# A change to a kernel

A Trainium2 kernel in raw Bass. Each change is traced through the code before it is run; then its result is given, and at the end why.

## The inputs

From the reference program:

~~~python
D_MODEL = 1024
BATCH = 1
SEQ = 256
DEPTH = 2
GRID_W = 64
CTX_LEN = 256
HEAD_DIM = 64
ROPE_THETA = 10000.0
NORM_EPS = 1e-6
NEG_INF = -1e30
SWA_HEADS = 8
SWA_KV_HEADS = 2
WINDOW = 128
BLOCK = 128
RWKV_HEADS = 8
RWKV_WIDTH = RWKV_HEADS * HEAD_DIM
DECAY_LORA = 64
AAA_LORA = 64
GATE_LORA = 128
RWKV_GN_EPS = 64e-5
DIFF_HEADS = 4
DIFF_V_DIM = 2 * HEAD_DIM
DIFF_SUBLN_EPS = 1e-5
N_BRANCHES = 3
D_FF = 2816
N_EXPERTS = 8
TOP_K = 2
D_FF_EXPERT = 3584
MOE_BLOCK = 128
N_DENSE = (DEPTH + 1) // 2
N_MOE = DEPTH // 2
SWA_Q = SWA_HEADS * HEAD_DIM
SWA_KV = SWA_KV_HEADS * HEAD_DIM
RWKV_SPLITS = (RWKV_WIDTH, RWKV_WIDTH, RWKV_WIDTH, DECAY_LORA, DECAY_LORA, AAA_LORA, AAA_LORA, GATE_LORA)
RWKV_COLS = 3 * RWKV_WIDTH + 2 * DECAY_LORA + 2 * AAA_LORA + GATE_LORA
DIFF_QK = DIFF_HEADS * 2 * HEAD_DIM
DIFF_V = DIFF_HEADS * DIFF_V_DIM
IN_SPLITS = (SWA_Q, SWA_KV, SWA_KV, RWKV_COLS, DIFF_QK, DIFF_QK, DIFF_V, N_BRANCHES * D_MODEL)
~~~

The reference program's inputs, by name, type and shape:

~~~text
x: float32 [1, 256, 1024]
c: float32 [1, 1024]
ctx: float32 [1, 256, 1024]
c_ctx: float32 [1024]
ada_w: float32 [2, 1024, 6144]
ada_b: float32 [2, 6144]
pre_mix_g: float32 [2, 1024]
post_mix_g: float32 [2, 1024]
pre_ffn_g: float32 [2, 1024]
post_ffn_g: float32 [2, 1024]
w_in: float32 [2, 1024, 7296]
swa_sink: float32 [2, 8]
rwkv_mu_prev: float32 [2, 1920]
rwkv_mu_next: float32 [2, 1920]
rwkv_w0: float32 [2, 2, 512]
rwkv_w_up: float32 [2, 2, 64, 512]
rwkv_a0: float32 [2, 2, 512]
rwkv_a_up: float32 [2, 2, 64, 512]
rwkv_g_up: float32 [2, 128, 512]
rwkv_k_k: float32 [2, 512]
rwkv_k_a: float32 [2, 512]
rwkv_r_k: float32 [2, 8, 64]
rwkv_lnx_g: float32 [2, 512]
rwkv_lnx_b: float32 [2, 512]
diff_lambda: float32 [2, 4, 64]
diff_subln_g: float32 [2, 128]
proj_swa: float32 [2, 512, 1024]
proj_rwkv: float32 [2, 512, 1024]
proj_diff: float32 [2, 512, 1024]
w_out: float32 [2, 1024, 1024]
ffn_w_gate: float32 [1, 1024, 2816]
ffn_w_up: float32 [1, 1024, 2816]
ffn_w_down: float32 [1, 2816, 1024]
router_w: float32 [1, 1024, 8]
moe_w_gate: float32 [1, 8, 1024, 3584]
moe_w_up: float32 [1, 8, 1024, 3584]
moe_w_down: float32 [1, 8, 3584, 1024]
~~~

## The kernel

This version passes the check below. Parts that the changes do not touch are left out, as marked.

~~~python
import math
from contextlib import ExitStack
import numpy as np
import concourse.bass as bass
from concourse import mybir
D = 1024
T = 512
SEQ = 256
KT = D // 128
HD = 64
CH = 64
NCH = T // CH
# ... lines 13 to 32 left out
VEC_L = _at
def tables():
# ... lines 35 to 73 left out
TAB_W = _at
# ... lines 75 to 77 left out
        self.banks, self.full, self.free = banks, full, free
# ... lines 79 to 94 left out
class Stream:
    def __init__(self, chunks, sems, slots):
# ... lines 97 to 99 left out
        for n, parts in enumerate(chunks):
# ... lines 101 to 111 left out
class Seen:
    def __init__(self):
        self.n = {}
    def __call__(self, sem, k=1):
        self.n[sem.name] = self.n.get(sem.name, 0) + k
        return self.n[sem.name]
def trunk(nc, io, out, dbg=None, stop=None):
# ... lines 119 to 124 left out
    with ctx:
        def sb(name, shape, dt=f32):
            return ctx.enter_context(nc.sbuf_tensor(name, shape, dt))
        def sem(name):
            return ctx.enter_context(nc.semaphore(name))
        HT = sb("HT", [128, KT, T])
# ... lines 131 to 133 left out
        YA = sb("YA", [128, 4, T])
        YB = sb("YB", [128, 4, T])
        YC = sb("YC", [128, 4, T])
        tab = sb("tab", [128, TAB_W])
        vec = sb("vec", [128, 2 * VEC_L + 16])
        rep = sb("rep", [128, 2, 8 + 256])
# ... lines 140 to 152 left out
        ar = sb("ar", [128, AR_W])
        def V(l, name, i=None):
            a, w = VEC[name]
            a += l * VEC_L
            return vec[:, a:a + w] if i is None else vec[:, a + i:a + i + 1]
        def tb(name):
            a, w = TAB[name]
            return tab[:, a:a + w]
        eye, perm, swap, blk, ones = tb("eye"), tb("perm"), tb("swap"), tb("blk"), tb("ones")
        masks = tb("masks").rearrange("p (m d c) -> p m d c", m=10, d=2)
        def area(at, n, w=T):
            return ar[:, at:at + n * w].rearrange("p (n w) -> p n w", n=n)
        Rr, Rk, Rv, Rkk = area(0, 4), area(2048, 4), area(4096, 4), area(6144, 4)
        Ra = ar[:, 8192:12288].rearrange("p (d j t) -> p d j t", d=2, j=4)
        CW = CH + 1
        Rc = ar[:, 12288:12288 + 2 * 4 * NCH * CW].rearrange("p (d j c w) -> p d j c w", d=2, j=4, c=NCH)
        TR0 = 12288 + 2 * 4 * NCH * CW
        HTf = HT[:, :, :].rearrange("p k t -> p (k t)")
        ATf = AT[:, :, :].rearrange("p k t -> p (k t)")
        YBf = YB[:, :, :].rearrange("p j t -> p (j t)")
        tail = [ar[:, TR0 + i * 512:TR0 + i * 512 + 512] for i in range(8)]
# ... lines 174 to 181 stand in the diff
        CC = ar[:, TR0 + 8 * 512:TR0 + 8 * 512 + 8 * CW].rearrange("p (q w) -> p q w", q=8)
        assert TR0 + 8 * 512 + 8 * CW <= AR_W
        tmpT = [HTf[:, i * 512:i * 512 + 512] for i in range(3, 7)] + tail[0:5]
        tmpO = tail[0:2]
        thw, wdin, adin, gdin, sgd = tmpT[4:9]
        sgt = [HTf[:, 0:512], HTf[:, 512:1024]]
        onesw = HTf[:, 1024:1024 + CH]
        rowb = area(0, 2)
        Qs, Qd = area(0, 4), area(2048, 4)
        Ks = area(4096, 2)
        Kd = area(5120, 4)
        Vt = area(7168, 4, 640)
        Pb = ar[:, 9728:9728 + 2048].rearrange("p (i c t) -> p i c t", i=2, c=2)
        PTb = area(11776, 2)
# ... lines 196 to 210 left out
        Psel = ar[:, 17920:18432].rearrange("p (i b t) -> p i b t", i=2, b=2)
        Pw = area(18432, 2, CAP)
        PwT = area(18688, 2, SEQ)
        htm = area(19200, 2, 256)
        Ysb = ar[:, 19712:20736]
        htmp = area(19456, 2)
        banks = [ctx.enter_context(nc.psum_tensor(f"bank{i}", [128, 512], f32))[:, :] for i in range(8)]
        A = Ring(banks[0:3], sem("a_full"), sem("a_free"))
        V_ = Ring(banks[3:6], sem("v_full"), sem("v_free"))
        S = Ring(banks[6:8], sem("s_full"), sem("s_free"))
        A2 = Ring(banks[0:3], sem("a2_full"), sem("a2_free"))
        V2 = Ring(banks[3:6], sem("v2_full"), sem("v2_free"))
        S2 = Ring(banks[6:8], sem("s2_full"), sem("s2_free"))
        flag_ready = sem("flag_ready")
# ... lines 225 to 231 stand in the diff
        at_spilled, at_reloaded = sem("input_spilled"), sem("input_reloaded")
        g_spilled, g_reloaded = sem("recurrence_gate_spilled"), sem("recurrence_gate_reloaded")
        stored = sem("stored")
        silc_ready = sem("silc_ready")
        coef_ready = sem("coef_ready")
        h_ready = sem("h_ready")
        sq_ready = sem("sq_ready")
        at_scaled = sem("at_scaled")
        at_ready = sem("at_ready")
        dve_step = sem("dve_step")
        act_step = sem("act_step")
        to_pe_a = sem("act_to_pe")
        to_pe_v = sem("vector_to_pe")
        to_act = sem("vector_to_act")
        to_dve = sem("act_to_vector")
        lam_in, lam_out = sem("exponent_ready"), sem("exponential_ready")
        to_pool = sem("vector_to_pool")
        p_ready = sem("p_ready")
        m_ready = sem("m_ready")
        es_ready = sem("es_ready")
# ... lines 252 to 254 left out
        def chunk(*parts):
            at, res = 0, []
            for src in parts:
                n = src.shape[1] * src.shape[2]
                res.append((at, src))
# ... lines 260 to 262 left out
        for l in range(2):
            wi = io["w_in"][l]
            for j in range(12):
                chunk(kxn(io["ada_w"][l], slice(512 * j, 512 * j + 512)))
# ... lines 267 to 269 left out
            chunk(small(io["rwkv_w_up"][l].rearrange("d r n -> (d r) n")),
                  small(io["rwkv_a_up"][l].rearrange("d r n -> (d r) n")), small(io["rwkv_g_up"][l]))
# ... lines 272 to 275 left out
            for b, w in enumerate(("proj_swa", "proj_rwkv", "proj_diff")):
                chunk(kxn(wi, slice(C_GATE + D * b, C_GATE + D * b + 512)))
                chunk(kxn(io[w][l], slice(0, D)))
                chunk(kxn(wi, slice(C_GATE + D * b + 512, C_GATE + D * b + D)))
            for j in range(2):
                chunk(kxn(io["w_out"][l], slice(512 * j, 512 * j + 512)))
            if l == 0:
                for j in range(FT // 2):
                    c = slice(256 * j, 256 * j + 256)
                    chunk(kxn(io["ffn_w_gate"][0], c), kxn(io["ffn_w_up"][0], c))
                for j in range(KT):
                    chunk(kxn(io["ffn_w_down"][0], slice(128 * j, 128 * j + 128)))
            else:
                chunk(kxn(io["router_w"][0], slice(0, NE)))
                first_moe = len(chunks)
                for e in range(NE):
                    for j in range(ET // 2):
                        c = slice(256 * j, 256 * j + 256)
                        chunk(kxn(io["moe_w_gate"][0, e], c), kxn(io["moe_w_up"][0, e], c))
                    for j in range(ET // 4):
                        rows = slice(512 * j, 512 * j + 512)
                        chunk(kxn(io["moe_w_down"][0, e, rows, :], slice(0, D)))
        W = Stream(chunks, w_in, WR)
        W2 = Stream(chunks[first_moe:], [sem(f"overflow_weights_in_{i}") for i in range(SLOTS)], WR)
# ... lines 300 to 312 left out
            qbs = range(2 if l else 0, 4)
            return ([("s", u, qb) for u in range(8) for qb in qbs] + [("d", h, qb) for h in range(4) for qb in qbs])
        both = ((0, V_), (1, S))
        marks, pool_n = {}, [0]
        done, built = [False], set()
        def stage(name):
            if stop is not None and name == stop:
                done[0] = True
            if not done[0]:
                built.add(name)
            return not done[0]
        at_spill = nc.dram_tensor("input_spill", (D, T), f32, kind="Internal").ap()
        g_spill = nc.dram_tensor("recurrence_gate_spill", (512, T), f32, kind="Internal").ap()
        spill = nc.dram_tensor("residual_spill", (D, SEQ), f32, kind="Internal").ap()
        block = ctx.enter_context(nc.Block())
# ... lines 328 to 334 stand in the diff
                if l == 0:
# ... lines 336 to 341 stand in the diff
                    for i in range(4):
                        last = pe.transpose(bank[:, 2 * i:2 * i + 2], rowb[0:2, j % 2, 128 * i:128 * i + 128],
                                            eye[0:2, 0:2])
                    last.then_inc(V_.full, 1)
                    V_.done(("turn", l, j))
                for j in range(12):
                    pe.wait_ge(*landed())
                    w = arrive().rearrange("p (k n) -> p k n", k=KT)
                    bank = A.claim()
                    pe.wait_ge(A.free, A.due)
                    for k in range(KT):
                        last = mm(bank[0:2, :], silc[:, k, :], w[:, k, :], k == 0, k == KT - 1)
                    last.then_inc(A.full, 1)
                    A.done()
                    release(A)
                    jobs.append(A.made)
                    if j:
                        turn(j - 1)
                turn(11)
            def squares_sum(l, n, c0, src, wait):
                bank = A.claim()
                pe.wait_ge(A.free, A.due)
                for k in range(n):
                    wait(k)
# ... lines 366 to 387 stand in the diff
                            pe.wait_ge(to_pe_v, seen(to_pe_v))
                            bank = A.claim()
                            pe.wait_ge(A.free, A.due)
                            last = mm(bank, blk, tmpT[m], True, True)
                            last.then_inc(A.full, 1)
                            A.done(("kknorm", l, m))
                pe.wait_ge(*landed())
                up = arrive()[:, 0:3 * 512].rearrange("p (i n) -> p i n", i=3)
                pe.wait_ge(to_pe_a, seen(to_pe_a))
                for d in range(2):
                    for j in range(4):
                        bank = A.claim()
                        pe.wait_ge(A.free, A.due)
                        last = mm(bank, up[64 * d:64 * d + 64, 0, 128 * j:128 * j + 128],
                                  thw[64 * d:64 * d + 64, :], True, True)
                        last.then_inc(A.full, 1)
                        A.done(("decay", l, d, j))
                pe.wait_ge(V_.free, V_.jobs[(("rw", l, 3), 1)])
# ... lines 406 to 421 left out
            def products(ring, terms, d, name=None):
                bank = ring.claim()
                pe.wait_ge(ring.free, ring.due)
                for q in range(4):
                    for n, (lhs, rhs) in enumerate(terms):
# ... lines 427 to 430 left out
            def narrow_products(ring, terms, d, name=None):
                bank = ring.claim()
                pe.wait_ge(ring.free, ring.due)
                for q, h in hq[8 * d:8 * d + 8]:
                    for n, (lhs, rhs) in enumerate(terms):
# ... lines 436 to 446 left out
            def recurrence_step(l, i):
# ... lines 448 to 450 left out
                for d, ring in both:
                    products(ring, [(tr["aa"], tr["ba"])], d)
                for d, ring in both:
                    products(ring, [(tr["ba"], tr["aa"])], d, ("LT", l, i, d))
# ... lines 455 to 461 left out
                A.done(("vt", l, i))
                for d, ring in both:
                    products(ring, [(tr["ka"], tr["aa"])], d, ("MT", l, i, d))
                transposes(tr["ba"])
                transposes(tr["ka"])
                if y:
                    for d, ring in both:
                        narrow_products(ring, [(tr["ba"], ra)], d)
                    for d, ring in both:
                        narrow_products(ring, [(tr["ka"], ra)], d)
                pe.wait_ge(A.free, A.jobs[("vt", l, i)])
                for d, ring in both:
                    pe.wait_ge(ring.free, ring.jobs[("MT", l, i, d)])
                    products(A, [(tr["aa"], tr["S"]), (tr["MT"], tr["vt"])], d, ("G", l, i, d))
                for n in range(5):
# ... lines 477 to 479 left out
                    if n == 1 and i < 4:
# ... lines 481 to 483 left out
                        last = mm(bank, blk, tr["tmp"], True, True)
# ... lines 485 to 491 left out
                for d, ring in both:
                    pe.wait_ge(ring.free, ring.jobs[("XT", l, i, d, 4)])
                    pe.wait_ge(A.free, A.jobs[("G", l, i, d)])
                    narrow_products(A, [(tr["XT"], tr["G"])], d, ("U", l, i, d))
                for d, ring in both:
                    pe.wait_ge(A.free, A.jobs[("U", l, i, d)])
                    if y:
                        narrow_products(ring, [(tr["S"], ra), (tr["U"], tr["RBT"]), (tr["vt"], tr["RKT"])], d)
                for d, ring in both:
                    products(ring, [(tr["bt"], tr["U"]), (tr["kt"], tr["vt"])], d)
            def recurrence_output(l):
                c0 = C0s[l]
                for what in ("mean", "var"):
                    for j in range(4):
# ... lines 506 to 509 left out
                        src = YA[:, j, c0:T] if what == "mean" else tmpO[j % 2][:, c0:T]
                        last = mm(bank[:, c0:T], blk, src, True, True)
                        last.then_inc(ring.full, 1)
                        ring.done(("gn" + what, l, j))
            def rope(l, tiles):
                for n, x in enumerate(tiles):
# ... lines 516 to 520 left out
            def attention_inputs(l):
# ... lines 522 to 525 left out
                feature_major(w8(arrive(), 512), 4, c0, A, ("qs", l))
# ... lines 527 to 529 left out
                feature_major(w, 1, 0, A, ("ks", l))
# ... lines 531 to 540 left out
                feature_major(w8(arrive(), 512), 4, c0, A, ("qd", l))
                release(A)
                pe.wait_ge(*landed())
                feature_major(w8(arrive(), 512), 4, 0, A, ("kd", l))
# ... lines 545 to 565 left out
            def attention(l):
                its = items(l)
                def scores(n):
                    kind, u, qb = its[n]
                    nk = SEQ if qb < 2 else T
                    qc = slice(128 * qb, 128 * qb + 128)
                    for c in range(1 if kind == "s" else 2):
                        h = u % 2 if kind == "s" else c
                        q = Qs[:, u // 2, qc] if kind == "s" else Qd[:, u, qc]
                        k = Ks[:, 0 if u // 4 == h else 1, 0:nk] if kind == "s" else Kd[:, u, 0:nk]
                        bank = S.claim()
                        pe.wait_ge(S.free, S.due)
                        last = mm(bank[:, 0:nk], q[64 * h:64 * h + 64, :], k[64 * h:64 * h + 64, :], True, True)
                        last.then_inc(S.full, 1)
                        S.done(("sc", l, n, c))
                def turn(n):
                    kind, u, qb = its[n]
# ... lines 583 to 587 left out
                    last.then_inc(A.full, 1)
                    A.done(("pt", l, n))
                def values(n):
                    kind, u, qb = its[n]
                    pe.wait_ge(A.free, A.jobs[("pt", l, n)])
                    bank = V_.claim()
                    pe.wait_ge(V_.free, V_.due)
                    nb = 2 if qb < 2 else 4
                    for b in range(nb):
                        if kind == "s":
                            h, g = u % 2, u // 4
                            last = mm(bank[64 * h:64 * h + 64, 0:128], Vt[:, b, 64 * g:64 * g + 64],
                                      PTb[:, n % 2, 128 * b:128 * b + 128], b == 0, b == nb - 1)
                        else:
                            last = mm(bank[:, 0:128], Vt[:, b, 128 + 128 * u:256 + 128 * u],
# ... lines 603 to 611 stand in the diff
                        values(n - 2)
                for j in range(4):
                    pe.wait_ge(to_pe_a, seen(to_pe_a))
                    bank = A.claim()
                    pe.wait_ge(A.free, A.due)
                    last = mm(bank[:, C0s[l]:T], ones, SQd[:, j, C0s[l]:T], True, True)
                    last.then_inc(A.full, 1)
                    A.done()
            def merge(l):
                c0 = C0s[l]
                pe.wait_ge(to_pe_v, seen(to_pe_v))
                for b, y in enumerate((YA, YB, YC)):
                    pe.wait_ge(*landed())
                    g = arrive().rearrange("p (k n) -> p k n", k=KT)
                    pe.wait_ge(*landed())
# ... lines 627 to 640 left out
                        pe.wait_ge(V_.free, V_.due)
                        for k in range(4):
                            last = mm(bank[:, c0:T], p[:, k, 128 * j:128 * j + 128], y[:, k, c0:T], k == 0, k == 3)
                        last.then_inc(V_.full, 1)
                        V_.done(("merge", l, b, j))
                    release(V_)
                    release(V_)
                pe.wait_ge(V_.free, V_.jobs[("merge", l, 2, KT - 1)])
                for j in range(2):
                    pe.wait_ge(*landed())
                    w = arrive().rearrange("p (k n) -> p k n", k=KT)
                    feature_major(w, 4, c0, A, ("wo", l, j), src=MG)
                    release(A)
                squares_sum(l, KT, c0, SQ, lambda k: pe.wait_ge(A.free, A.jobs[(("wo", l, k // 4), k % 4)]))
# ... lines 655 to 661 stand in the diff
                    for i in range(2):
                        for g, ring in enumerate((A, V_)):
# ... lines 664 to 669 stand in the diff
                    release(V_)
                pe.wait_ge(V_.free, V_.jobs[("hid", l, FT - 1)])
                for j in range(KT):
                    pe.wait_ge(*landed())
                    w = arrive()[:, 0:FT * 128].rearrange("p (k n) -> p k n", k=FT)
                    bank = A.claim()
                    pe.wait_ge(A.free, A.due)
                    for k in range(FT):
                        last = mm(bank, w[:, k, :], hid[:, k, :], k == 0, k == FT - 1)
                    last.then_inc(A.full, 1)
                    A.done(("dn", l, j))
                    release(A)
                squares_sum(l, KT, 0, AT, lambda k: pe.wait_ge(A.free, A.jobs[("dn", l, k)]))
            def moe(l):
                pe.wait_ge(at_ready, seen(at_ready, KT))
# ... lines 685 to 715 left out
                experts(0, A, V_, S, W)
                pe.wait_ge(flag_ready, 1)
                crowded = pe.value_load(flag[0:1, 0:1], min_val=0, max_val=1)
                with pe.If(crowded > 0):
                    pe.wait_ge(A.free, A.made)
                    pe.wait_ge(V_.free, V_.made)
                    pe.wait_ge(S.free, S.made)
# ... lines 723 to 733 left out
            def experts(p, A, V_, S, W):
# ... lines 735 to 753 left out
                def combine(e):
                    pe.wait_ge(S.free, S.jobs[("y", p, e)])
# ... lines 756 to 765 left out
                for e in range(NE):
                    pe.wait_ge(V_.free, V_.jobs[("gather", p, e)])
                    for j in range(ET // 2):
                        pe.wait_ge(*W.landed())
                        w = W.arrive().rearrange("p (g k n) -> p g k n", g=2, k=KT)
                        for g, ring in enumerate((A, V_)):
# ... lines 772 to 788 left out
                    for h in range(2):
                        ys.append(S.banks[(S.made + h) % 2])
                        pe.wait_ge(S.free, max(0, S.made + h - 1))
                    for j in range(ET // 4):
                        pe.wait_ge(*W.landed())
                        w = W.arrive().rearrange("p (k n) -> p k n", k=4)
                        for k in range(4):
                            f_ = 4 * j + k
                            for h in range(2):
                                last = mm(ys[h], hidm[:, f_, :], w[:, k, 512 * h:512 * h + 512], f_ == 0, f_ == ET - 1)
                                if f_ == ET - 1:
                                    last.then_inc(S.full, 1)
                                    S.done(("y", p, e))
# ... lines 802 to 804 left out
                        else:
                            W.release(S)
                combine(NE - 1)
            for l in range(2):
# ... lines 809 to 813 left out
                if stage(f"rwstep{l}"):
                    S.start(("steps", l))
                    for i in range(NCH):
                        recurrence_step(l, i)
                    recurrence_output(l)
                if stage(f"attn{l}"):
                    attention_inputs(l)
                    S.start(("scores", l))
                    attention(l)
                if stage(f"merge{l}"):
                    merge(l)
                if stage(f"ffn{l}"):
                    norm(C0s[l])
                    (ffn if l == 0 else moe)(l)
        done[0] = False
        marks.clear()
# ... lines 830 to 836 stand in the diff
                own[s.name] = own.get(s.name, 0) + 1
                ins.then_inc(s, 1)
                if wait:
                    act.wait_ge(s, own[s.name])
            def f(out, in_, func, **k):
                return act.activation(out, in_, func, **k)
            def free(ins, name=None):
                ins.then_inc(A.free, 1)
                if name is not None:
                    marks[name] = A.taken
            a(f(silc[:, :, :].rearrange("p k s -> p (k s)"), vec[:, 2 * VEC_L:2 * VEC_L + 16], ACT.Silu), silc_ready)
            def ada(l):
                for j in range(12):
                    bank = A.take()
                    act.wait_ge(A.full, A.taken)
                    if j >= 2:
                        act.wait_ge(V_.full, V_.jobs[("turn", l, j - 2)])
                    free(f(rowb[0:2, j % 2, :], bank[0:2, :], ACT.Copy))
            def root(c0, n, eps_col, name):
                bank = A.take()
                act.wait_ge(A.full, A.taken)
                free(f(RS[:, 0, c0:T], bank[:, c0:T], ACT.Sqrt, scale=1.0 / n, bias=cvec[:, eps_col:eps_col + 1]), name)
# ... lines 859 to 864 stand in the diff
                    a(f(AT[:, k, c0:T], HT[:, k, c0:T], ACT.Square), sq_ready)
                root(c0, D, 0, ("root", l, which))
                for k in range(KT):
                    for s in range(c0 // SEQ, 2):
                        act.wait_ge(at_scaled, seen(at_scaled))
                        ins = f(AT[:, k, SEQ * s:SEQ * s + SEQ], AT[:, k, SEQ * s:SEQ * s + SEQ], ACT.Identity,
                                bias=mods[:, (0 if which == "mix" else 24) + k, s:s + 1])
                    a(ins, at_ready)
            def recurrence_inputs(l):
                if l:
                    act.wait_ge(spilled, 16)
                for j in range(4):
                    bank = A.take()
                    act.wait_ge(A.full, A.taken)
                    if j:
# ... lines 880 to 882 left out
                act.wait_ge(V_.free, V_.jobs[(("rw", l, 3), 0)])
# ... lines 884 to 898 left out
                act.wait_ge(V_.free, V_.jobs[(("rw", l, 3), 2)])
# ... lines 900 to 917 left out
                    e = CH if d == 0 else 0
                    ins = f(eS[:, i % 2, 1, qs], CC[:, qs, e], ACT.Exp, scale=-KAPPA)
                a(ins, to_dve)
            def recurrence_step(l, i):
                if i == 0:
                    decays(l, 0)
                bank = A.take()
                act.wait_ge(A.full, A.taken)
                for h in range(2):
                    ins = f(head_blocks(tr["vt"], h, 0, 8), bank[64 * h:64 * h + 64, :].rearrange("p (q w) -> p q w", q=8),
                            ACT.Copy)
                free(ins)
                for n in ("bt", "kt"):
                    for d in range(2):
# ... lines 932 to 937 stand in the diff
                    g = tr["G"].rearrange("p (q w) -> p q w", q=8)
                    for h in range(2):
                        ins = f(g[64 * h:64 * h + 64, 4 * d:4 * d + 4, :], head_blocks(bank, h, 0, 4), ACT.Copy)
                    free(ins)
                if i < NCH - 1:
                    decays(l, i + 1)
                for d in range(2):
                    bank = A.take()
                    act.wait_ge(A.full, A.taken)
                    u = bank[:, 256 * d:256 * d + 256].rearrange("p (q w) -> p q w", q=4)
                    for h in range(2):
                        ins = f(head_blocks(tr["U"], h, 4 * d, 4 * d + 4), u[64 * h:64 * h + 64, :, :], ACT.Copy)
                    free(ins)
            def recurrence_output(l):
# ... lines 952 to 971 left out
            def attention(l):
                its = items(l)
                for n in range(len(its) + 1):
                    if n < len(its):
                        kind, u, qb = its[n]
                        nk = SEQ if qb < 2 else T
                        for c in range(1 if kind == "s" else 2):
                            bank = S.take()
                            act.wait_ge(S.full, S.taken)
# ... lines 981 to 983 left out
                            f(Pb[:, n % 2, c, 0:nk], bank[:, 0:nk], ACT.Exp, scale=HD ** -0.5,
                              bias=st[:, n % 4, c, 1:2], accum_out=st[:, n % 4, c, 2:3]).then_inc(S.free, 1)
                            marks[("exp", l, n, c)] = S.taken
                        if kind == "s":
                            a(f(st[:, n % 4, 0, 3:4], st[:, n % 4, 0, 1:2], ACT.Exp, bias=rep[:, l, u:u + 1]),
                              es_ready)
                    if n >= 1:
                        kind, u, qb = its[n - 1]
# ... lines 992 to 1037 left out
            def moe(l):
# ... lines 1039 to 1041 left out
                experts(0, A, V_, S)
# ... lines 1043 to 1050 left out
            def experts(p, A, V_, S):
                for e in range(NE):
                    for j in range(ET // 2):
# ... lines 1054 to 1059 left out
                        marks[("silu", p, e, j)] = A.taken
                    if e:
                        act.wait_ge(V_.full, V_.jobs[("combine", p, e - 1)])
                    for h in range(2):
                        bank = S.take()
                        act.wait_ge(S.full, S.taken)
                        f(Ysb[:, 512 * h:512 * h + 512], bank[:, :], ACT.Copy).then_inc(S.free, 1)
            for l in range(2):
# ... lines 1068 to 1076 left out
                if stage(f"attn{l}"):
                    attention_inputs(l)
                    S.begin(("scores", l))
# ... lines 1080 to 1086 left out
                f(cvec[:, 30:31], cvec[:, 0:1], ACT.Copy).then_inc(act_step, 1)
        done[0] = False
        @block.vector
        def _(dve):
            seen = Seen()
            own = {}
            chain = [dve_step]
            def v(ins, s=None, wait=True):
                s = s or chain[0]
                own[s.name] = own.get(s.name, 0) + 1
                ins.then_inc(s, 1)
                if wait:
                    dve.wait_ge(s, own[s.name])
            def vf(ins, wait=True):
                ins.then_inc(V_.free, 1)
# ... lines 1102 to 1114 stand in the diff
                    bank = V_.take()
                    dve.wait_ge(V_.full, V_.taken)
                    vf(TT(mods[:, 4 * j:4 * j + 4, :], bank[:, 0:8].rearrange("p (i s) -> p i s", s=2),
                          V(l, "ada_b")[:, 4 * j:4 * j + 4].unsqueeze(2).to_broadcast([128, 4, 2]), ALU.add))
                for n, (m, g, add) in enumerate(((8, "pre_mix", 1.0), (16, "post_mix", 0.0), (32, "pre_ffn", 1.0),
                                                 (40, "post_ffn", 0.0))):
                    v(STT(coef[:, n, :, :], mods[:, m:m + 8, :], add,
                          V(l, g).unsqueeze(2).to_broadcast([128, 8, 2]), ALU.add, ALU.mult))
            def norm(l, c0, which):
                dve.wait_ge(A.free, marks[("root", l, which)])
                v(dve.reciprocal(RS[:, 1, c0:T], RS[:, 0, c0:T]))
                ci = 0 if which == "mix" else 2
                for k in range(KT):
                    for s in range(c0 // SEQ, 2):
                        c = slice(SEQ * s, SEQ * s + SEQ)
                        v(STT(AT[:, k, c], HT[:, k, c], coef[:, ci, k, s:s + 1], RS[:, 1, c], ALU.mult, ALU.mult),
                          at_scaled, wait=False)
            def recurrence_inputs(l):
# ... lines 1133 to 1138 left out
                for n in range(RT_TILES):
# ... lines 1140 to 1152 left out
                    if n >= 11:
                        j = n - 11
                        dve.wait_ge(A.free, marks[("kkroot", l, j)])
# ... lines 1156 to 1162 left out
                for n in range(8):
                    d, j = n // 4, n % 4
                    dve.wait_ge(A.free, marks[("sg", l, n)])
# ... lines 1166 to 1177 left out
                dve.wait_ge(A.free, marks[("rate", l, 7)])
                v(TS(cv2, V(l, "k_a"), -2.0, 2.0, ALU.mult, ALU.add))
            def bonus_in(l, j):
                t = tr["tmp"]
# ... lines 1182 to 1197 left out
            def operands(l, i):
                y = not (l == 1 and i < 4)
                dve.wait_ge(to_dve, seen(to_dve))
                ka = V(l, "k_a").unsqueeze(2).to_broadcast([128, 4, CH])
                for d in range(2):
# ... lines 1203 to 1205 left out
                    kb, bb = (tr["tmp"][:, 256 * k:256 * k + 256].rearrange("p (q w) -> p q w", q=4) for k in (0, 1))
                    v(STT(kb, Ra[:, d, :, c], -1.0, ka, ALU.add, ALU.mult), wait=False)
# ... lines 1208 to 1212 left out
                    for h in range(2):
                        ps = slice(64 * h, 64 * h + 64)
                        o = lambda n: head_blocks(tr[n], h, 4 * d, 4 * d + 4)
                        v(STT(o("aa"), Rkk[ps, :, c], -1.0, g("E2")[ps, :, :], ALU.mult, ALU.mult), wait=False)
                        v(TT(o("ba"), bb[ps, :, :], g("E3")[ps, :, :], ALU.mult), wait=False)
                        last = (d, h) == (1, 1)
                        v(TT(o("ka"), kb[ps, :, :], g("E3")[ps, :, :], ALU.mult), to_pe_v if last else dve_step,
                          wait=not last and h == 1)
            def recurrence_step(l, i):
# ... lines 1222 to 1226 left out
                def b64(x):
                    return x.rearrange("p (q w) -> p q w", w=64)
                def b128(x):
                    return x.rearrange("p (q w) -> p q w", w=128)
                def masked(n, m):
                    for d, ring in both:
                        bank = ring.take()
                        dve.wait_ge(ring.full, ring.taken)
                        TT(b64(half(tr[n], d)), b64(bank[:, :]), mk(m, d), ALU.mult).then_inc(ring.free, 1)
                def masked_narrow(n, m):
                    for d, ring in both:
                        bank = ring.take()
                        dve.wait_ge(ring.full, ring.taken)
                        c = slice(256 * d, 256 * d + 256)
# ... lines 1241 to 1247 stand in the diff
                    operands(l, 0)
                for d, ring in both:
                    bank = ring.take()
                    dve.wait_ge(ring.full, ring.taken)
                    x = half(tr["X"], d)
                    v(TT(b64(x), b64(bank[:, :]), mk(M_LEVEL, d), ALU.mult))
                    TT(b128(x), b128(x), eyes, ALU.add).then_inc(ring.free, 1)
                for d, ring in both:
                    bank = ring.take()
                    dve.wait_ge(ring.full, ring.taken)
                    x = half(tr["XT"], d)
                    v(TT(b64(x), b64(bank[:, :]), mk(M_PAIR_T, d), ALU.mult))
# ... lines 1260 to 1265 stand in the diff
                if i < NCH - 1:
                    centre(l, i + 1)
                if i < 4:
                    bonus_in(l, i)
                for n in range(5):
                    masked("T1", M_LEVEL + 1 + n)
                    if n == 1 and i < 4:
                        bonus_out(i)
                    for d, ring in both:
                        if n < 4:
                            bank = ring.take()
                            dve.wait_ge(ring.full, ring.taken)
                            TT(half(tr["X"], d), bank[:, :], half(tr["X"], d), ALU.add).then_inc(ring.free, 1)
                        bank = ring.take()
# ... lines 1280 to 1291 left out
                for d, ring in both:
                    bank = ring.take()
                    dve.wait_ge(ring.full, ring.taken)
                    TT(half(tr["S"], d), bank[:, :], half(tr["S"], d), ALU.add).then_inc(ring.free, 1)
                    if i < NCH - 1:
                        dve.wait_ge(ring.free, ring.taken)
                        v(TT(b128(half(tr["S"], d)), b128(half(tr["S"], d)),
                             eS[:, i % 2, 1, 4 * d:4 * d + 4].unsqueeze(2).to_broadcast([128, 4, 128]), ALU.mult),
                          wait=False)
            def recurrence_output(l):
                c0 = C0s[l]
                dve.wait_ge(V_.free, V_.taken)
                dve.wait_ge(S.free, S.taken)
# ... lines 1305 to 1316 left out
                for j in range(4):
                    y = YA[:, j, c0:T]
                    dve.wait_ge(A.free, marks[("gnroot", l, j)])
# ... lines 1320 to 1324 left out
            def attention_inputs(l):
# ... lines 1326 to 1333 left out
                for n, x in enumerate(rope_tiles):
# ... lines 1335 to 1339 left out
                lv = rep[:, l, 8:264].rearrange("p (i n) -> p i n", i=4)
# ... lines 1341 to 1343 left out
                v(TS(sink8, rep[:, l, 0:8], HD ** 0.5, None, ALU.mult))
                v(TS(cvec[:, 7:8], V(l, "subln", 0), 1.0 - LAM[l], None, ALU.mult), lam_in)
            def attention(l):
                its = items(l)
                dve.wait_ge(lam_out, seen(lam_out))
                v(STT(cvec[:, 6:7], cvec[:, 4:5], LAM[l], cvec[:, 5:6], ALU.add, ALU.subtract))
                def maxima(n):
                    kind, u, qb = its[n]
                    nk = SEQ if qb < 2 else T
                    for c in range(1 if kind == "s" else 2):
                        dve.wait_ge(S.full, S.jobs[("sc", l, n, c)])
                        bank = S.banks[(S.jobs[("sc", l, n, c)] - 1) % 2]
# ... lines 1356 to 1365 left out
                def normalise(n):
                    kind, u, qb = its[n]
# ... lines 1368 to 1370 left out
                    dve.wait_ge(S.free, marks[("exp", l, n, 0 if kind == "s" else 1)])
# ... lines 1372 to 1381 left out
                def empty(n):
                    kind, u, qb = its[n]
# ... lines 1384 to 1392 left out
                for n in range(len(its) + 3):
                    if n < len(its):
                        maxima(n)
                    if 1 <= n <= len(its):
# ... lines 1397 to 1402 left out
                for j in range(4):
                    dve.wait_ge(A.free, marks[("dfroot", l, j)])
# ... lines 1405 to 1407 left out
            def merge(l):
                c0 = C0s[l]
                n = 0
                for b in range(3):
                    for j in range(KT):
                        dve.wait_ge(A.free, marks[("sgb", l, n)])
# ... lines 1414 to 1423 left out
            def post(l, c0, which, src):
                dve.wait_ge(A.free, marks[("postroot", l, which)])
                v(dve.reciprocal(RS[:, 1, c0:T], RS[:, 0, c0:T]))
                ci = 1 if which == "mix" else 3
                for k in range(KT):
                    for s in range(c0 // SEQ, 2):
                        c = slice(SEQ * s, SEQ * s + SEQ)
                        x = src(k, c)
                        v(STT(x, x, coef[:, ci, k, s:s + 1], RS[:, 1, c], ALU.mult, ALU.mult))
                        v(TT(HT[:, k, c], HT[:, k, c], x, ALU.add), dve_step if s == 0 else h_ready)
            def ffn(l):
                for n in range(FT):
                    dve.wait_ge(A.free, marks[("silu", l, n)])
# ... lines 1437 to 1481 left out
            def experts(p, A, V_):
# ... lines 1483 to 1517 left out
                for e in range(NE):
                    if e < NE - 1:
                        select(e + 1)
                    for j in range(ET // 2):
                        dve.wait_ge(A.free, marks[("silu", p, e, j)])
# ... lines 1523 to 1537 left out
            for l in range(2):
# ... lines 1539 to 1542 left out
                    recurrence_inputs(l)
                if stage(f"rwstep{l}"):
                    S.begin(("steps", l))
                    for i in range(NCH):
                        recurrence_step(l, i)
                    recurrence_output(l)
                if stage(f"attn{l}"):
                    attention_inputs(l)
                    attention(l)
                if stage(f"merge{l}"):
                    merge(l)
                if stage(f"ffn{l}"):
                    norm(l, C0s[l], "ffn")
                    (ffn if l == 0 else moe)(l)
            v(dve.memset(cvec[:, 3:4], 0.0), to_pool)
# ... lines 1558 to 1568 stand in the diff
                pool.wait_ge(at_ready, KT * (1 + 2 * l))
                pool.dma_start(at_dram, AT[:, :, :]).then_inc(at_spilled, 16)
                pool.wait_ge(A.free, marks[("g", l, 3)])
                pool.dma_start(g_dram, YB[:, :, :]).then_inc(g_spilled, 16)
            def reload_input(l):
                pool.wait_ge(g_spilled, 16 * (l + 1))
                pool.dma_start(YB[:, :, :], g_dram).then_inc(g_reloaded, 16)
                pool.wait_ge(at_spilled, 16 * (l + 1))
                pool.dma_start(AT[:, :, :], at_dram).then_inc(at_reloaded, 16)
            if "rwin0" in built:
                spill_input(0)
            if "rwstep0" in built:
                pool.wait_ge(to_pool, 1)
                reload_input(0)
                pool.dma_start(HT[:, :, :], xt).then_inc(reloaded, 16)
            if "rwin1" in built:
                pool.wait_ge(h_ready, 2 * KT)
                pool.dma_start(spill.rearrange("(k p) t -> p k t", p=128), HT[:, :, SEQ:T]).then_inc(spilled, 16)
                spill_input(1)
            if "rwstep1" in built:
# ... lines 1589 to 1591 left out
                pool.dma_start(HT[:, :, SEQ:T], spill.rearrange("(k p) t -> p k t", p=128)).then_inc(reloaded, 16)
            if done[0]:
# ... lines 1594 to 1598 left out
                env = dict(HT=HT, AT=AT, YA=YA, YB=YB, YC=YC, ar=ar, mods=mods, coef=coef, cvec=cvec)
# ... lines 1600 to 1604 left out
            pool.dma_start(out.rearrange("(k p) t -> p k t", p=128), HT[:, :, SEQ:T]).then_inc(stored, 16)
            pool.wait_ge(stored, 16)
        @block.sync
        def _(sp):
            def load(W, count):
                for n in range(count):
# ... lines 1611 to 1613 left out
                    for at, src in W.chunks[n]:
                        size = src.shape[1] * src.shape[2]
                        dst = WR[:, n % SLOTS, at:at + size].rearrange("p (k n) -> p k n", k=src.shape[1])
                        sp.dma_start(dst, src).then_inc(W.sems[n % SLOTS], 16)
# ... lines 1618 to 1626 left out
def layout(inputs):
# ... lines 1628 to 1637 left out
    a["vectors"] = np.ascontiguousarray(np.concatenate(vs + [cc], 1))
    rep = np.concatenate([np.asarray(inputs["swa_sink"], f), np.asarray(inputs["diff_lambda"], f).reshape(2, 256)], 1)
    a["repeated"] = np.ascontiguousarray(np.broadcast_to(rep[None], (128, 2, 264)))
    a["xt"] = np.ascontiguousarray(np.concatenate([np.asarray(inputs["ctx"][0]).T, np.asarray(inputs["x"][0]).T], 1))
    a["tables"] = tables()
    return a
def kernel(**inputs):
# ... lines 1645 to 1648 left out
    io = {n: nc.dram_tensor("in_" + n, a.shape, mybir.dt.float32, kind="ExternalInput").ap() for n, a in arrays.items()}
    out = nc.dram_tensor("result", (D, SEQ), mybir.dt.float32, kind="ExternalOutput").ap()
    trunk(nc, io, out)
    r = run_bass_kernel_spmd(nc, [{"in_" + n: a for n, a in arrays.items()}], core_ids=[0])
    return np.ascontiguousarray(r.results[0]["result"].T)[None]
~~~

## The check

Each version is built for the chip and then run in the instruction-level simulator with its race detector on. The run must end, and the outputs must be finite and agree with the reference within bounds. A version can fail by a data race, a semaphore race, a deadlock, NaN or inf, wrong values, a read of memory that it has not written, or a refusal by the build. The simulator fills memory that was never written with NaN and refuses most reads of bytes that still belong to an earlier tile. The race detector takes semaphore waits and drains, with what follows from them, as order. Queue order serves between TensorE's matmuls and transposes, except in the row-tile case below; on another engine it does not order a compute instruction's write after an earlier compute instruction's read, whatever the distance. It also counts as data races, when nothing orders them, two engines on one PSUM bank and 32-partition quadrant, reads included; two matmuls from different row tiles of one tiling mode into one bank and quadrant; and two Pool instructions in which different Q7 cores both read or both write the same 16 partitions, the cores being counted from each operand's start partition. A wait on an engine's compute instruction covers its earlier compute instructions. Most reads of SBUF or PSUM bytes last written under another tensor's name are refused, padding included.

## Change 1, to the kernel above

~~~diff
--- before.py
+++ after.py
@@ -174,8 +174,8 @@
         tr = {n: HTf[:, i * 1024:i * 1024 + 1024] for i, n in enumerate(("aa", "ba", "ka", "LT"))}
         tr.update({n: ATf[:, i * 1024:i * 1024 + 1024] for i, n in enumerate(("X", "XT", "T1", "bt"))})
         tr.update({n: ar[:, TR0 + i * 1024:TR0 + i * 1024 + 1024] for i, n in enumerate(("kt", "vt", "MT"))})
-        tr["RBT"], tr["RKT"] = tail[6:8]
-        tr.update({n: YBf[:, i * 512:i * 512 + 512] for i, n in enumerate(("ra0", "ra1", "G", "tmp"))})
+        tr["ra0"], tr["tmp"] = tail[6:8]
+        tr.update({n: YBf[:, i * 512:i * 512 + 512] for i, n in enumerate(("ra1", "G", "RBT", "RKT"))})
         tr["S"] = RS[:, :, :].rearrange("p i t -> p (i t)")
         tr["E10"], tr["E11"], tr["E2"], tr["E3"] = tr["ra0"], tr["ra1"], tail[4], tail[5]
         tr["U"] = tr["X"]
@@ -225,7 +225,7 @@
         dve_step2 = sem("dve_step2")
         down_step = [sem("down_step_0"), sem("down_step_1")]
         w_in = [sem(f"weights_in_{i}") for i in range(SLOTS)]
-        consts_in = sem("consts_in")
+        vectors_in, consts_in = sem("vectors_in"), sem("consts_in")
         x_in = sem("x_in")
         spilled = sem("residual_spilled")
         reloaded = sem("residual_reloaded")
@@ -328,7 +328,7 @@
         @block.tensor
         def _(pe):
             seen = Seen()
-            pe.wait_ge(consts_in, 64)
+            pe.wait_ge(vectors_in, 16)
             def mm(o, lhsT, rhs, first, last):
                 return pe.matmul(o, lhsT, rhs, start=first, stop=last)
             def ada(l):
@@ -336,6 +336,8 @@
                     pe.wait_ge(silc_ready, seen(silc_ready))
                 jobs = []
                 def turn(j):
+                    if l == 0 and j == 0:
+                        pe.wait_ge(consts_in, 32)
                     pe.wait_ge(A.free, jobs[j])
                     bank = V_.claim()
                     pe.wait_ge(V_.free, V_.due)
@@ -366,22 +368,23 @@
                     last = mm(bank[:, c0:T], ones, src[:, k, c0:T], k == 0, k == n - 1)
                 last.then_inc(A.full, 1)
                 A.done()
-            def feature_major(w, n_tiles, c0, ring, tag, src=None):
+            def feature_major(w, n_tiles, c0, ring, tag, src=None, first=False):
                 for i in range(n_tiles):
                     bank = ring.claim()
                     pe.wait_ge(ring.free, ring.due)
                     for k in range(KT):
+                        if first and i == 0:
+                            pe.wait_ge(at_ready, seen(at_ready))
                         last = mm(bank[:, c0:T], w[:, k, 128 * i:128 * i + 128], (AT if src is None else src)[:, k, c0:T], k == 0,
                                   k == KT - 1)
                     last.then_inc(ring.full, 1)
                     ring.done((tag, i))
             def recurrence_inputs(l):
-                pe.wait_ge(at_ready, seen(at_ready, KT))
                 for j in range(4):
                     n = 4 if j < 3 else 3
                     pe.wait_ge(*landed())
                     w = arrive()[:, 0:KT * 128 * n].rearrange("p (k n) -> p k n", k=KT)
-                    feature_major(w, n, 0, V_, ("rw", l, j))
+                    feature_major(w, n, 0, V_, ("rw", l, j), first=(j == 0))
                     release(V_)
                     if j == 2:
                         for m in range(4):
@@ -603,9 +606,13 @@
                                       PTb[:, n % 2, 128 * b:128 * b + 128], b == 0, b == nb - 1)
                     last.then_inc(V_.full, 1)
                     V_.done(("pv", l, n))
+                scores(0)
+                issued = 1
                 for n in range(len(its) + 2):
-                    if n < len(its):
-                        scores(n)
+                    ahead = n + 1 if n + 1 < len(its) and its[n + 1][0] == "s" else n
+                    while issued <= min(ahead, len(its) - 1):
+                        scores(issued)
+                        issued += 1
                     if 1 <= n <= len(its):
                         turn(n - 1)
                     if n >= 2:
@@ -655,7 +662,6 @@
             def norm(c0):
                 squares_sum(0, KT, c0, AT, lambda k: pe.wait_ge(sq_ready, seen(sq_ready)))
             def ffn(l):
-                pe.wait_ge(at_ready, seen(at_ready, KT))
                 for j in range(FT // 2):
                     pe.wait_ge(*landed())
                     w = arrive().rearrange("p (g k n) -> p g k n", g=2, k=KT)
@@ -664,6 +670,8 @@
                             bank = ring.claim()
                             pe.wait_ge(ring.free, ring.due)
                             for k in range(KT):
+                                if (j, i, g) == (0, 0, 0):
+                                    pe.wait_ge(at_ready, seen(at_ready))
                                 last = mm(bank, w[:, g, k, 128 * i:128 * i + 128], AT[:, k, :], k == 0, k == KT - 1)
                             last.then_inc(ring.full, 1)
                             ring.done(("hid", l, 2 * j + i))
@@ -830,7 +838,11 @@
         @block.scalar
         def _(act):
             seen = Seen()
-            act.wait_ge(consts_in, 64)
+            act.dma_start(vec[:, :], io["vectors"]).then_inc(vectors_in, 16)
+            act.dma_start(tab[:, :], io["tables"]).then_inc(consts_in, 16)
+            act.dma_start(rep[:, :, :], io["repeated"]).then_inc(consts_in, 16)
+            act.dma_start(HT[:, :, :], io["xt"].rearrange("(k p) t -> p k t", p=128)).then_inc(x_in, 16)
+            act.wait_ge(vectors_in, 16)
             act.wait_ge(coef_ready, 1)
             own = {}
             def a(ins, s, wait=False):
@@ -859,6 +871,7 @@
             def norm(l, c0, which):
                 if l == 0 and which == "mix":
                     act.wait_ge(x_in, 16)
+                    act.wait_ge(consts_in, 32)
                 for k in range(KT):
                     if l or which == "ffn":
                         act.wait_ge(h_ready, seen(h_ready))
@@ -932,6 +945,8 @@
                         bank = A.take()
                         act.wait_ge(A.full, A.taken)
                         free(f(tr[n][:, 512 * d:512 * d + 512], bank[:, :], ACT.Copy))
+                if i == 0:
+                    act.wait_ge(g_spilled, 16 * (l + 1))
                 for d in range(2):
                     bank = A.take()
                     act.wait_ge(A.full, A.taken)
@@ -1102,13 +1117,14 @@
                 if wait:
                     dve.wait_ge(V_.free, V_.taken)
             TT, TS, STT = dve.tensor_tensor, dve.tensor_scalar, dve.scalar_tensor_tensor
-            dve.wait_ge(consts_in, 64)
+            dve.wait_ge(vectors_in, 16)
             v(dve.memset(cvec[:, 0:1], 1e-6))
             v(dve.memset(cvec[:, 1:2], 64e-5))
             if stop:
                 for x in (YA, YB, YC):
                     v(dve.memset(x[:, :, :], 0.0))
             v(dve.memset(cvec[:, 2:3], 1e-5), coef_ready)
+            dve.wait_ge(consts_in, 32)
             dve.wait_ge(x_in, 16)
             def ada(l):
                 for j in range(12):
@@ -1241,7 +1257,6 @@
                         TT(b64(tr[n][:, c]), b64(bank[:, c]), mk(m, d)[:, 0:4, :], ALU.mult).then_inc(ring.free, 1)
                 if i == 0:
                     dve.wait_ge(at_spilled, 16 * (l + 1))
-                    dve.wait_ge(g_spilled, 16 * (l + 1))
                     for n in ("aa", "ba", "ka", "vt", "S"):
                         v(dve.memset(tr[n], 0.0))
                     centre(l, 0)
@@ -1260,6 +1275,8 @@
                     v(TT(b128(x), b128(x), eyes, ALU.add), wait=False)
                     TT(b64(half(tr["LT"], d)), b64(bank[:, :]), mk(M_STRICT_T, d), ALU.mult).then_inc(ring.free, 1)
                 masked("MT", M_STRICT_T)
+                if i == 0:
+                    dve.wait_ge(g_spilled, 16 * (l + 1))
                 if y:
                     masked_narrow("RBT", M_INCL_T)
                     masked_narrow("RKT", M_INCL_T)
@@ -1558,11 +1575,7 @@
             pool_n[0] = own[to_pool.name]
         @block.gpsimd
         def _(pool):
-            pool.dma_start(tab[:, :], io["tables"]).then_inc(consts_in, 16)
-            pool.dma_start(vec[:, :], io["vectors"]).then_inc(consts_in, 16)
-            pool.dma_start(rep[:, :, :], io["repeated"]).then_inc(consts_in, 32)
             xt = io["xt"].rearrange("(k p) t -> p k t", p=128)
-            pool.dma_start(HT[:, :, :], xt).then_inc(x_in, 16)
             g_dram = g_spill.rearrange("(j p) t -> p j t", p=128)
             at_dram = at_spill.rearrange("(k p) t -> p k t", p=128)
             def spill_input(l):
~~~

### Trace

1. Hunks in order.
- Tile map: `ra0`, `tmp` move to `tail[6:8]`; `ra1`, `G`, `RBT`, `RKT` fill YB columns 0, 512, 1024, 1536.
- Semaphores: `vectors_in` is added beside `consts_in`.
- PE start waits `vectors_in` 16; `turn(0)` of layer 0 waits `consts_in` 32.
- `feature_major` gains `first`; `recurrence_inputs` waits `at_ready` one k at a time on V_.
- PE attention issues scores one item ahead on ring S.
- `ffn` waits `at_ready` per k in its first tile.
- ACT starts four loads (vec, tab, rep, HT), waits `vectors_in`, and waits `consts_in` in the first norm.
- ACT step 0 waits `g_spilled` before the G copies.
- DVE start splits its constant waits; in step 0 `g_spilled` moves from before the memsets to after `masked("MT")`.
- Pool loses the four loads and keeps `xt`.

2. Start-up loads. vec adds 16 to `vectors_in`; tab and rep add 16 each to `consts_in`. The only `consts_in` threshold is 32, the full total, so partial completions of two DMAs cannot meet it. The Trainium skill's DMA page says that only the full increment shows that data landed. The first PE use of `eye` is in `turn`, behind 32. ACT's `silc` reads vec, behind `vectors_in` 16. The first norm waits `x_in` and `consts_in`, and DVE waits for both before `ada`. The later Pool write of HT follows `to_pool`, which follows DVE's `x_in` wait. No early reader is found.

3. `at_ready`. ACT posts eight increments per norm. The old PE wait took `seen(at_ready, KT)`; the new code takes 1 through 8 for k = 0..7, with i == 0 only. In the FFN, `(j, i, g) == (0, 0, 0)` also consumes eight. After layer 0 the count is 16, and layer 1's recurrence takes 17 to 24. This matches Pool's `KT * (1 + 2 * l)`, 24. All later tiles read AT after the eighth wait. Closed.

4. Scores ahead. At n = 0, jobs 0 and 1 are issued. At n = 1, job 2 needs S bank 0, freed by exp(0). At a middle n, `scores(n+1)` needs exp(n-1). ACT reaches exp(n-1) after the P copy of item n-3, whose turn PE issued at iteration n-2. At the last "s" item the next kind is "d", so `ahead` is n, and "d" items are issued in their own iteration as before. At the end `min(ahead, len(its) - 1)` bounds it. Does ACT overwrite `Pb[:, n % 2]` too soon? Its iteration n-1 already handles item n-2's transposed result. No cycle shows, and the claim order on S is unchanged.

5. YB users before the gate spill ends. Pool reads YB in `pool.dma_start(g_dram, YB[:, :, :])`. E10 is now `tail[6]`; E11 is YB 0..511. The index used by `decays` is in left-out lines; `eS[:, i % 2, ...]` and the pair of names suggest step parity. With parity, `decays(l, 0)` writes `tail[6]` and `decays(l, 1)` writes YB. The latter is issued after `act.wait_ge(g_spilled, 16 * (l + 1))`. G is copied after that wait, and RBT and RKT after DVE's own wait. `tmp`, used by `operands(l, 0)`, is outside YB. YB itself closes on that reading.

6. New positions in `ar`. TR0 = 12288 + 2·4·8·65 = 16448. `tail[6]` is 19520..20031 and `tail[7]` is 20032..20543; CC starts at 20544. `tmpT` uses only `tail[0:5]`, and kt, vt, MT cover tails 0 to 5. Hence ra0 and tmp touch no input temporary. PE's reads of RBT and RKT in the last step precede its final products, which DVE takes before recurrence output, ahead of the reload.

7. What else did the removed early `g_spilled` wait order? Pool starts that DMA after `pool.wait_ge(A.free, marks[("g", l, 3)])`. DVE's old wait therefore also followed ACT's last gate copy and every ACT instruction before it. The new code keeps only `at_spilled`, which hangs on `at_ready` and says nothing of the gate path.

The memsets behind it write `for n in ("aa", "ba", "ka", "vt", "S")`. vt is ar TR0+1024..TR0+2047, thus `tail[2]` and `tail[3]`. From `thw, wdin, adin, gdin, sgd = tmpT[4:9]`, adin is `tail[2]` and gdin is `tail[3]`. The vt memset therefore overwrites gdin.

8. Are gdin's readers finished? gdin is the third tile of the fourth input weight. ACT waits for its evacuation with `act.wait_ge(V_.free, V_.jobs[(("rw", l, 3), 2)])`, and the gate input sgd is formed after that. DVE's last printed wait in `recurrence_inputs` is `dve.wait_ge(A.free, marks[("rate", l, 7)])`.

If ACT forms sgd after its eight rate jobs, that wait does not cover the read. The lines holding the two ACT loops are left out. The printed PE order is decay products, then the wait for job 1 (adin), which feeds the rates. ACT's wait for job 2 comes 15 hidden lines after the wait for job 0, room for tanh, the decay loop and the rate loop. The following 18 lines must hold sgd, the gate loop and most of `decays`. The printed layout favours decay, rate, gate.

9. Can another edge order this pair? `at_spilled`: Pool issues it before waiting on `("g", l, 3)`, so no. `TS(cv2, ...)` is DVE's own work. `S.begin` is bookkeeping whose body is left out. `to_dve` is waited in `operands`, after the memsets. So ACT's read of `tail[3]` and DVE's vt memset have no printed order. The engines are independent processors, as the Trainium skill's architecture page states, so nothing implicit helps.

10. Other temporaries under the memsets. adin is read by the rate products, done by `("rate", l, 7)`. `sgt` in HTf 0..1023 is covered by the sg waits and DVE's own use. sgd is `tail[4]`, under E2: `decays` on ACT comes after ACT has taken all four gate banks. Only gdin under vt is exposed.

11. Weighing. The start-up split, per-k waits, score lookahead and YB remap close on the printed counts. The moved `g_spilled` wait also carried the order between gate input and vt, and no printed wait replaces it. If the hidden ACT order is rate before gate, the race exists on every schedule in layer 0's first step. If sgd came before the rates, the kernel would likely pass. The forecast is a data race on `tail[3]` between ACT's gdin read and DVE's vt memset.

Verdict before the run: it fails with a data race (chance of passing: 37 in 100).

### Result

The version failed with a data race.

~~~text
RaceCondition: Single-core race (core 0)
WRITE(ar) without proper synchronization with prior op READ(ar) which is Activation instruction #64, but this WRITE is only synchronized with Activation instructions through #63.
Prior Instruction I-19333 : ACT Activation wait:S[v_free]>=27 out=[dt.float32@ar_set+18496:[[21100, 128], [1, 512]]] in=[dt.float32@ar_set+17984:[[21100, 128], [1, 512]], 0, 1, 0] func=ActivationFunctionType.Sigmoid  update:S[act_to_pe]++1
Current Instruction I-22261 : DVE Memset wait:S[dve_step]>=115 out=[dt.float32@ar_set+17472:[[21100, 128], [1, 1024]]] mode=Const constant=0  update:S[dve_step]++1
~~~

## Trying a fix

Steps 7 to 9 found it. I-19333 is the sigmoid reading gdin at ar+17984, `tail[3]`; I-22261 is DVE's vt memset from 17472, 1024 wide. DVE is ordered only through Activation #63. The repair can restore the `("g", l, 3)` edge before the memsets.

~~~diff
--- before.py
+++ after.py
@@ -1258,4 +1258,5 @@
                 if i == 0:
                     dve.wait_ge(at_spilled, 16 * (l + 1))
+                    dve.wait_ge(A.free, marks[("g", l, 3)])
                     for n in ("aa", "ba", "ka", "vt", "S"):
                         v(dve.memset(tr[n], 0.0))
~~~

The last gate copy follows the sigmoid on ACT, so the wait covers the read of `tail[3]`. Pool already waits for the same mark, and the old `g_spilled` wait depended on it, so no new cycle or count arises. The gate spill still overlaps the memsets and early products. The remaining risk is a second fault hidden behind this stop, in the remapped YB tiles, whose parity rests on left-out lines, or in the scores issued ahead. Chance of passing: 84 in 100.

The patched version passed the check.

The run confirms that the wait on `marks[("g", l, 3)]` cures the race; the patched version was not run on a chip. That the last gate copy follows the sigmoid rests on left-out ACT lines. The spill stays free to overlap the memsets. The patch orders somewhat more than the reported race needs: only vt lies over `gdin`, yet aa, ba, ka and S now wait too. Placing the wait before a separate vt memset, with the other four ahead of it, would let those four overlap the gate path. No hunk was tested alone.

## Why change 1 failed

Order between two engines comes only from semaphore waits and drains and what follows from them; this is the checker's rule, and the Trainium skill's architecture page says that engines synchronize only through semaphores. Before the change, Pool's gate spill carried that order to DVE.

On a chip the pair is really unordered, but three 1024-element memsets stand between. At one cycle per element at 0.96 GHz they take over 3 µs; whether the Sigmoid could be that late is not run, so harm is unclear.

The trace in hindsight. Steps 7 to 9 decided it and hold: the moved wait, vt over `tail[2]` and `tail[3]`, and the missing edge. The counts in steps 3 and 6 hold too: `at_ready` reaches 24 in layer 1, and CC starts at 20544.

Step 8 inferred from left-out ACT lines that the gate Sigmoid follows the rates. The result bears out what mattered: DVE's waits did not reach that Sigmoid. Step 5's reading of `decays` by step parity was also a guess. The patched version keeps that layout and passes, which supports it without printing the lines. Of the memset pairs, the message names only gdin under vt; the patched version puts all five memsets behind the new wait, so its pass does not test step 10 on the others. The trace named no second fault, and the run showed none.

To carry over. When a semaphore wait is moved later or removed, list everything its increment had transitively followed, here ACT's gate path behind Pool's spill, and check each access now ahead of the wait against the earlier accesses that conflict with it on every aliased range, unless another edge orders them.
